# A change to a kernel

A Trainium2 kernel in Tile for eight cores. Each change is traced through the code before it is run; then its result is given, and at the end why.

## The inputs

From the reference program:

~~~python
D_MODEL = 1024
BATCH = 1
SEQ = 1024
DEPTH = 1
PLE_DIM = 256
EPS = 1e-6
GMLP_WIDTH = 1024
GMLP_GROUPS = 4
GMLP_GROUP_DIM = GMLP_WIDTH // GMLP_GROUPS
GMLP_CHUNK = 128
HGRN_HEADS = 8
HGRN_KEY_DIM = 128
HGRN_VAL_DIM = 128
HGRN_FORGET_WIDTH = HGRN_HEADS * HGRN_KEY_DIM
HGRN_WIDTH = HGRN_HEADS * HGRN_VAL_DIM
HGRN_CHUNK = 32
COL_SIZES = (GMLP_WIDTH, GMLP_WIDTH, GMLP_WIDTH, HGRN_FORGET_WIDTH, HGRN_FORGET_WIDTH, HGRN_WIDTH, HGRN_WIDTH, D_MODEL, D_MODEL)
IN_COLS = sum(COL_SIZES)
SPLIT_POINTS = tuple(int(c) for c in np.cumsum(COL_SIZES)[:-1])
kernel_name = "hybrid_gmlp_hgrn2_gated_block"
_first_inputs = setup_float32
_narrow_inputs = setup_float32
~~~

The reference program's inputs, by name, type and shape, before any split over the cores:

~~~text
x: bfloat16 [1, 1024, 1024]
p: bfloat16 [1, 1, 1024, 256]
w_in: bfloat16 [1, 1024, 9216]
gmlp_ln_g: bfloat16 [1, 1024]
gmlp_ln_b: bfloat16 [1, 1024]
gmlp_w_s: bfloat16 [1, 4, 128, 128]
gmlp_b_s: bfloat16 [1, 4, 128]
hgrn_lb_logits: bfloat16 [2, 1024]
hgrn_norm_g: bfloat16 [1, 8, 128]
w_branch_a: bfloat16 [1, 1024, 1024]
w_branch_b: bfloat16 [1, 1024, 1024]
w_out: bfloat16 [1, 1024, 1024]
g_pre: bfloat16 [1, 1024]
g_post: bfloat16 [1, 1024]
w_ple: bfloat16 [1, 256, 1024]
w_ple_gate: bfloat16 [1, 1024, 1024]
b_ple_gate: bfloat16 [1, 1024]
g_ple: bfloat16 [1, 1024]
~~~

## The kernel

This version passes the check below.

~~~python
from concourse import mybir, bass
import concourse.tile as tile
from concourse.libnrt import get_dma_mask_from_physical, logical_to_physical_core_id, PhysicalAddress
BF = mybir.dt.bfloat16
F16 = mybir.dt.float16
F32 = mybir.dt.float32
ACT = mybir.ActivationFunctionType
OP = mybir.AluOpType
AX = ("core_a", "core_b", "hbm")
EPS = 1e-6
FLOOR = 1e-4
POOL = mybir.EngineType.Pool
def input_shard_spec():
    return {
        "x": (None, AX, None),
        "gmlp_ln_g": (None, AX),
        "gmlp_ln_b": (None, AX),
        "gmlp_w_s": (None, ("core_a", "core_b"), None, None),
        "gmlp_b_s": (None, ("core_a", "core_b"), None),
        "hgrn_lb_logits": (None, AX),
        "hgrn_norm_g": (None, AX, None),
    }
def kernel(tc, ins, outs):
    nc = tc.nc
    out = outs[0]
    G = [list(range(8))]
    V, S, P, T, Y = nc.vector, nc.scalar, nc.gpsimd, nc.tensor, nc.sync
    x = ins["x"][0]
    win = ins["w_in"][0].rearrange("(k p) c -> p k c", p=128)
    with (
        tc.sbuf_pool(name="sb", bufs=1) as sb,
        tc.sbuf_pool(name="wk", bufs=2) as wk,
        tc.psum_pool(name="psA", bufs=1) as psA,
        tc.psum_pool(name="psB", bufs=4) as psB,
        tc.psum_pool(name="psC", bufs=3) as psC,
    ):
        def st(shape, dt=BF, name=None, tag=None):
            return sb.tile(shape, dt, name=name, tag=tag or name)
        def wt(shape, dt, name, tag):
            return wk.tile(shape, dt, name=name, tag=tag)
        def pa(shape, dt, name):
            return psA.tile(shape, dt, name=name, tag="a")
        def pb(shape, dt, name):
            return psB.tile(shape, dt, name=name, tag="b")
        def pc(shape, dt, name):
            return psC.tile(shape, dt, name=name, tag="c")
        hT = st([128, 8, 8, 128], BF, "hT")
        r_st = st([128, 8, 16], F32, "r_st")
        r_g = [st([128, 8, 2, 64], F16, f"r_g{w}") for w in range(2)]
        r_ya = [st([128, 8, 64], BF, f"r_ya{w}") for w in range(2)]
        r_ob = [st([128, 8, 64], BF, f"r_ob{w}") for w in range(2)]
        xo = st([128, 1024], BF, "xo")
        r_out = st([128, 8, 1024], BF, "r_out")
        coll = tc.collective(
            replica_groups=G,
            shared_outs=[hT[:], r_st[:], r_g[0][:], r_g[1][:], r_ya[0][:], r_ya[1][:], r_ob[0][:], r_ob[1][:], xo[:], r_out[:]],
            sems=17,
        )
        with coll as cc, tc.manual_schedule():
            xm = st([128, 1024], BF, "xm")
            Y.dma_start(out=xm[:, 0:512], in_=x[:, 0:512])
            S.dma_start(out=xm[:, 512:1024], in_=x[:, 512:1024])
            w = {}
            S.preload_act_table_set("exp_and_others")
            def load_w(name, col, width=128):
                w[name] = st([128, 8, width], BF, "w_" + name)
                Y.dma_start(out=w[name][:], in_=win[:, :, bass.ds(spid * width + col * 1024, width)])
            def cload(shape, src, name, dt=BF, eng=Y):
                t = st(shape, dt, name)
                eng.dma_start(out=t[:], in_=src)
                return t
            gpr = cload([8, 128], ins["g_pre"][0].rearrange("(k p) -> k p", p=128), "gpr", eng=S)
            lbl = cload([128, 2], ins["hgrn_lb_logits"].rearrange("a p -> p a"), "lbl", eng=S)
            zz = st([128, 512], BF, "zz")
            V.memset(zz[:].bitcast(F32), 0.0)
            def warm(widths):
                for n in widths:
                    wps = pc([128, 512], F32, "warm")
                    T.matmul(wps[:, 0:n], zz[:, 0:128], zz[:, 0:n], start=True, stop=True)
            warm([512] * 7)
            nh = st([128, 8], F32, "nh")
            P.memset(nh[:], -0.5)
            ident = st([128, 128], BF, "ident")
            P.memset(ident[:], 1.0)
            P.affine_select(out=ident[:], in_=ident[:], pattern=[[-1, 128]], compare_op=OP.is_equal,
                            fill=0.0, base=0, channel_multiplier=1)
            msk = st([128, 128], BF, "msk")
            P.memset(msk[:], 1.0)
            P.affine_select(out=msk[:], in_=msk[:], pattern=[[1, 128]], compare_op=OP.is_ge,
                            fill=0.0, base=0, channel_multiplier=-1)
            P.memset(msk[0:64, 64:128], 0.0)
            tril = st([128, 128], BF, "tril")
            P.memset(tril[:], 1.0)
            P.affine_select(out=tril[:], in_=tril[:], pattern=[[-1, 128]], compare_op=OP.is_ge,
                            fill=0.0, base=0, channel_multiplier=1)
            def rsq(ap):
                P.tensor_tensor(ap, ap, nh[0:ap.shape[0], 0:ap.shape[-1]], OP.pow)
            ones = st([128, 128], BF, "ones")
            V.memset(ones[:], 1.0)
            onesd = st([128, 128], BF, "onesd")
            V.memset(onesd[:], 1.0 / 128.0)
            ones32 = st([64, 128], F32, "ones32")
            V.memset(ones32[:], 1.0)
            spid = nc.sync.partition_id()
            load_w("f", 4)
            load_w("inp", 5)
            mine = st([128, 8, 128], BF, "mine")
            ssx = st([128, 6], F32, "ssx")
            junk = wt([128, 512], BF, "junk", "qt")
            junk2 = wt([128, 512], BF, "junk2", "za")
            tpg = pa([128, 8], BF, "tpg")
            T.transpose(tpg[:], gpr[:], ident[0:8, 0:8])
            warm([512] * 1)
            for n in range(2):
                c0 = n * 512
                S.activation(junk[:, n * 256:(n + 1) * 256], xm[:, c0:c0 + 256], ACT.Square, scale=1.0 / 32.0,
                             accum_out=ssx[:, n:n + 1])
                V.scalar_tensor_tensor(junk2[:, n * 256:(n + 1) * 256], xm[:, c0 + 256:c0 + 512], 1.0 / 1024.0,
                                       xm[:, c0 + 256:c0 + 512], OP.mult, OP.mult, accum_out=ssx[:, 2 + n:3 + n])
            V.scalar_tensor_tensor(ssx[:, 4:5], ssx[:, 0:1], EPS, ssx[:, 2:3], OP.add, OP.add)
            rx = st([128, 1], F32, "rx")
            V.scalar_tensor_tensor(rx[:], ssx[:, 1:2], ssx[:, 3:4], ssx[:, 4:5], OP.add, OP.add)
            rsq(rx[:])
            gpre = st([128, 8], F32, "gpre")
            V.tensor_copy(gpre[:], tpg[:])
            dgx = st([128, 128], BF, "dgx")
            V.tensor_scalar(dgx[:], ident[:], rx[:], None, OP.mult)
            for n in range(4):
                if n == 0:
                    tps = [pool_([128, 128], F32, "tp0") for pool_ in (pc, pb)]
                else:
                    tp = pc([128, 2, 128], F32, "tp")
                for k in range(2):
                    T.matmul(tps[k][:] if n == 0 else tp[:, k, :], xm[:, (n * 2 + k) * 128:(n * 2 + k + 1) * 128], dgx[:], start=True, stop=True)
                if n == 0:
                    S.activation(mine[:, 1, :], tps[1][:], ACT.Copy, scale=gpre[:, 1:2])
                    V.tensor_scalar(mine[:, 0, :], tps[0][:], gpre[:, 0:1], None, OP.mult)
                else:
                    V.tensor_tensor(mine[:, n * 2:n * 2 + 2, :], tp[:],
                                    gpre[:, n * 2:n * 2 + 2].unsqueeze(2).to_broadcast((128, 2, 128)), OP.mult)
                inc = cc.remote_dma_broadcast_einops(
                    hT[:, :, n * 2:n * 2 + 2, :].rearrange("p r k t -> p r (k t)"),
                    mine[:, n * 2:n * 2 + 2, :].rearrange("p k t -> p (k t)"),
                    remote_sem=cc.sems[11 + n], repeat="R p f -> S p R f")
            kalls = [st([128, 9, 512], BF, f"kall{hf}") for hf in range(2)]
            for ka in kalls:
                P.memset(ka[:, 1:8, :].rearrange("p i c -> p (i c)").bitcast(F32), 0.0)
            pid = nc.partition_id()
            for arm in tc.SwitchCoreId([POOL], n=128):
                me = arm.logical % 8
                base = arm.logical - me
                ph = [logical_to_physical_core_id(base + r, node_id_4=0, trn_type="TRN2") for r in range(8)]
                half = slice((me // 4) * 64, (me // 4) * 64 + 64)
                for i in range(2):
                    to = (me % 4) * 2 + i
                    ad = PhysicalAddress.from_phys(ph[to])
                    cc.remote_dma(xo[half, :], xm[i * 64:(i + 1) * 64, :], remote_sem=cc.sems[5], pid=ad.pnc,
                                  routing_id=ad.rid, dma_engine_mask=get_dma_mask_from_physical(ph[me], ph[to]))
                n_x = sum(bin(get_dma_mask_from_physical(ph[r], ph[me])).count("1") for r in (me // 2, 4 + me // 2))
                cc.wait_inc(cc.sems[5], n_x, acquire=[xo[:]])
            for n in range(4):
                cc.wait_inc(cc.sems[11 + n], inc, acquire=[hT[:, :, n * 2:n * 2 + 2, :]])
            warm([512] * 7)
            w["v"] = st([128, 8, 128], BF, "w_v")
            V.tensor_copy(w["v"][:, 0, 0:1], mine[:, 7, 0:1])
            Y.dma_start(out=w["v"][:], in_=win[:, :, bass.ds(spid * 128 + 1024, 128)])
            hg = cload([128, 1], ins["hgrn_norm_g"].rearrange("a h p -> p (a h)"), "hg")
            lng = cload([128, 1], ins["gmlp_ln_g"].rearrange("a p -> p a"), "lng")
            lnb_b = cload([128, 128], ins["gmlp_ln_b"][0:1, :].to_broadcast((128, 128)), "lnb_b")
            bs_b = cload([128, 128], ins["gmlp_b_s"][0, 0:1, :].to_broadcast((128, 128)), "bs_b")
            ws = cload([128, 128], ins["gmlp_w_s"][0, 0], "ws")
            load_w("u", 0)
            load_w("q", 3)
            load_w("zb", 6)
            load_w("za", 2)
            load_w("gate", 7, 256)
            po = st([128, 256], BF, "po")
            for wv in range(2):
                Y.dma_start(out=po[wv * 64:(wv + 1) * 64, :], in_=ins["p"][0, 0, bass.ds(spid * 64 + wv * 512, 64), :])
            gpostT = cload([128, 8], ins["g_post"][0].rearrange("(k p) -> p k", p=128), "gpostT")
            gpleT = cload([128, 8], ins["g_ple"][0].rearrange("(k p) -> p k", p=128), "gpleT")
            def wfull(name, kk_):
                src = ins[name][0]
                t = st([128, kk_, 1024], BF, name)
                for k in range(kk_):
                    Y.dma_start(out=t[:, k, :], in_=src[k * 128:(k + 1) * 128, :])
                return [t[:, k, :] for k in range(kk_)]
            wpl = wfull("w_ple", 2)
            wba = wfull("w_branch_a", 8)
            wbb = wfull("w_branch_b", 8)
            vbd = st([128, 8, 2, 128], BF, "vbd")
            V.memset(vbd[:].rearrange("p a b c -> p (a b c)").bitcast(F32), 0.0)
            d1 = st([128, 1024], F32, "d1")
            V.memset(d1[:], 0.0)
            ld = st([128, 8], F32, "ld")
            V.tensor_tensor(ld[:, 0:1], lbl[:, 0:1], lbl[:, 1:2], OP.subtract)
            S.activation(ld[:, 1:2], ld[:, 0:1], ACT.Tanh, scale=0.5)
            V.tensor_scalar(ld[:, 2:3], ld[:, 1:2], -0.25, 0.25, OP.mult, OP.add)
            V.tensor_scalar(ld[:, 3:4], ld[:, 1:2], 0.25, 0.75, OP.mult, OP.add)
            qs = 128.0 ** -0.5
            V.tensor_scalar(ld[:, 4:5], ld[:, 2:3], -qs, None, OP.mult)
            V.tensor_scalar(ld[:, 5:6], ld[:, 2:3], qs, None, OP.mult)
            Bc, Ac, nBs, Cs = ld[:, 2:3], ld[:, 3:4], ld[:, 4:5], ld[:, 5:6]
            def hs_(hf):
                return slice(hf * 512, (hf + 1) * 512)
            def hTw(k, hf):
                return hT[:, hf * 4:hf * 4 + 4, k, :]
            def proj_T(wt_, hf, mid=None, at=4):
                ps = pb([128, 512], F32, "pj")
                o3 = ps[:].rearrange("p (r t) -> p r t", r=4)
                for k in range(8):
                    if isinstance(mid, dict):
                        if k in mid:
                            mid[k]()
                    elif k == at and mid is not None:
                        mid()
                    T.matmul(o3, wt_[:, k, :], hTw(k, hf), start=(k == 0), stop=(k == 7))
                return ps
            def proj_tok(wt_, hf):
                ps = pb([128, 4, 128], F32, "pt")
                for i in range(4):
                    for k in range(8):
                        T.matmul(ps[:, i, :], hT[:, hf * 4 + i, k, :], wt_[:, k, :], start=(k == 0), stop=(k == 7))
                return ps
            kk = st([128, 1024], BF, "kk")
            Pc = st([128, 1024], F32, "Pc")
            iP = st([128, 1024], BF, "iP")
            CI = st([128, 128], F32, "CI")
            CE = st([128, 128], F32, "CE")
            cz = st([128, 128], F32, "cz")
            cd = st([128, 128], F32, "cd")
            V.memset(cd[:], 0.0)
            V.memset(CE[:].rearrange("p (c j) -> p c j", j=8)[:, :, 0:1], 1.0)
            vg = st([128, 8, 128], BF, "vg")
            s_st = st([128, 16], F32, "s_st")
            gu = st([128, 1024], BF, "gu")
            Sst = [st([128, 128], F32, "S0", tag="S0")]
            V.memset(Sst[0][:], 0.0)
            def f_kk(hf, th):
                S.activation(kk[:, hs_(hf)], th[:], ACT.Identity, scale=nBs, bias=Cs)
            def f_act(hf, ps):
                th = wt([128, 512], F32, "th", "th")
                S.activation(th[:], ps[:], ACT.Tanh, scale=0.5)
                return th
            def f_chain(hf, th):
                hs = hs_(hf)
                Fg = wt([128, 512], F32, "Fg", "Fg")
                if hf == 0:
                    V.tensor_scalar(Fg[:], th[:], Bc, Ac, OP.mult, OP.add)
                else:
                    S.activation(Fg[:], th[:], ACT.Identity, scale=Bc, bias=Ac)
                V.tensor_scalar(Fg[:], Fg[:], FLOOR, None, OP.max)
                f8 = Fg[:].rearrange("p (b r) -> p b r", r=8)
                d8 = d1[:, hs].rearrange("p (b r) -> p b r", r=8)
                V.tensor_copy(d8[:, :, 0:1], f8[:, :, 0:1])
                V.memset(f8[:, :, 0:1], 0.0)
                V.tensor_tensor_scan(Pc[:, hs], Fg[:], d1[:, hs], 0.0, OP.mult, OP.add)
            def c_ops():
                Bt = Pc[:].rearrange("p (b r) -> p b r", r=8)[:, :, 7]
                z8 = cz[:].rearrange("p (c j) -> p c j", j=8)
                c8 = cd[:].rearrange("p (c j) -> p c j", j=8)
                yield V.tensor_copy(cz[:], Bt)
                yield V.tensor_copy(c8[:, :, 0:1], z8[:, :, 0:1])
                yield V.memset(z8[:, :, 0:1], 0.0)
                yield V.tensor_tensor_scan(CI[:], cz[:], cd[:], 0.0, OP.mult, OP.add)
                yield V.tensor_copy(CE[:].rearrange("p (c j) -> p c j", j=8)[:, :, 1:8],
                                    CI[:].rearrange("p (c j) -> p c j", j=8)[:, :, 0:7])
            def inp_copy(hf, ps):
                S.copy(vbd[0:64, hf * 4:hf * 4 + 4, 0, :], ps[0:64, :, :])
                S.copy(vbd[64:128, hf * 4:hf * 4 + 4, 1, :], ps[64:128, :, :])
            def v_act(hf, ps):
                for i in range(4):
                    ii = hf * 4 + i
                    S.activation(vg[:, ii, :], ps[:, i, :], ACT.Gelu, accum_out=s_st[:, ii:ii + 1])
            def v_sq(hf):
                for i in range(4):
                    ii = hf * 4 + i
                    jk = wt([128, 128], BF, "jkv", "jkv")
                    V.scalar_tensor_tensor(jk[:], vg[:, ii, :], 1.0, vg[:, ii, :], OP.mult, OP.mult,
                                           accum_out=s_st[:, 8 + ii:9 + ii])
            q8 = st([128, 1024], BF, "q8")
            qp = st([128, 1024], BF, "qp")
            sc_sb = st([128, 1024], BF, "sc_sb")
            kT = st([128, 8, 128], BF, "kT")
            zb = st([128, 1024], BF, "zb")
            Sb = []
            def k_chain(hf, levels):
                hs = hs_(hf)
                ka = kalls[hf]
                B4 = Pc[:, hs].rearrange("p (c j r) -> p c j r", j=8, r=8)[:, :, :, 7]
                kb4 = ka[:, 0, :].rearrange("p (c j r) -> p c j r", j=8, r=8)
                for i in levels:
                    if i == 0:
                        V.tensor_tensor(ka[:, 0, :], iP[:, hs], kk[:, hs], OP.mult)
                        for j in range(1, 8):
                            cur = ka[:, j, :].rearrange("p (c j r) -> p c j r", j=8, r=8)
                            P.tensor_copy(cur[:, :, j, :], kb4[:, :, j, :])
                        continue
                    prev = ka[:, i - 1, :].rearrange("p (c j r) -> p c j r", j=8, r=8)
                    cur = ka[:, i, :].rearrange("p (c j r) -> p c j r", j=8, r=8)
                    V.tensor_tensor(cur[:, :, 0:i, :].rearrange("p c j r -> p c (j r)"),
                                    prev[:, :, 0:i, :].rearrange("p c j r -> p c (j r)"),
                                    B4[:, :, i - 1:i].to_broadcast((128, 8, 8 * i)), OP.mult)
            def h_kT(hf):
                tp = pa([128, 4, 128], BF, "tpk")
                for g in range(4):
                    T.transpose(tp[:, g, :], kalls[hf][:, 8, g * 128:(g + 1) * 128], ident[:])
                if hf == 0:
                    V.tensor_copy(kT[:, 0:4, :], tp[:])
                else:
                    S.copy(kT[:, 4:8, :], tp[:])
            def h_up(hf):
                ups = []
                for gp in range(2):
                    up = pc([128, 2, 256], F32, "up")
                    for g in range(2):
                        gg = hf * 4 + gp * 2 + g
                        T.matmul(up[:, g, :], kT[:, gg, :], vbd[:, gg, :, :], start=True, stop=True)
                    ups.append(up)
                return ups
            def h_state(hf, ups, c):
                ci = hf * 8 + c
                Sb.append(st([128, 128], BF, f"Sb{ci}", tag=f"Sb{ci % 8}"))
                S.copy(Sb[ci][:], Sst[ci][:])
                Sst.append(st([128, 128], F32, f"S{ci + 1}", tag=f"S{(ci + 1) % 4}"))
                V.scalar_tensor_tensor(Sst[ci + 1][:], Sst[ci][:], CI[:, ci * 8 + 7:ci * 8 + 8],
                                       ups[c // 4][:, (c // 2) % 2, (c % 2) * 128:(c % 2 + 1) * 128], OP.mult, OP.add)
            def h_q_act(hf, ps):
                qt = wt([128, 512], BF, "qt", "qt")
                S.activation(qt[:], ps[:], ACT.Silu)
                return qt
            def h_q(hf, qt):
                hs = hs_(hf)
                V.tensor_tensor(q8[:, hs], qt[:], Pc[:, hs], OP.mult)
                V.tensor_tensor(qp[:, hs].rearrange("p (b r) -> p b r", r=8),
                                q8[:, hs].rearrange("p (b r) -> p b r", r=8),
                                CE[:, hf * 64:(hf + 1) * 64].unsqueeze(2).to_broadcast((128, 64, 8)), OP.mult)
            def h_score(hf):
                sc = pc([128, 512], F32, "sc")
                for g in range(4):
                    t0 = g * 128
                    q4 = q8[:, hf * 512 + t0:hf * 512 + t0 + 128].rearrange("p (c j r) -> p c j r", j=8, r=8)
                    o4 = sc[:, t0:t0 + 128].rearrange("p (c j r) -> p c j r", j=8, r=8)
                    for i in range(8):
                        T.matmul(o4[:, :, i, :], kalls[hf][:, i, t0:t0 + 128], q4[:, :, i, :], start=True, stop=True)
                return sc
            def h_mask(hf, sc):
                V.tensor_tensor(sc_sb[:, hs_(hf)].rearrange("p (g t) -> p g t", t=128),
                                sc[:].rearrange("p (g t) -> p g t", t=128),
                                msk[:].unsqueeze(1).to_broadcast((128, 4, 128)), OP.mult)
            def h_out(hf):
                op = pc([128, 512], F32, "op")
                for g in range(4):
                    gg = hf * 4 + g
                    for c in range(2):
                        ci = gg * 2 + c
                        lc = g * 128 + c * 64
                        tt = slice(hf * 512 + lc, hf * 512 + lc + 64)
                        T.matmul(op[:, lc:lc + 64], vbd[:, gg, c, :], sc_sb[:, tt], start=True, stop=False)
                        T.matmul(op[:, lc:lc + 64], Sb[ci][:], qp[:, tt], start=False, stop=True)
                osq = wt([128, 512], BF, "osq", "sq")
                S.activation(osq[:], op[:], ACT.Square)
                return op, osq
            def h_ss(hf, osq):
                ss = pa([128, 4], F32, "ss")
                for g in range(4):
                    T.matmul(ss[:, g:g + 1], osq[:, g * 128:(g + 1) * 128], ones[:, 0:1], start=True, stop=True)
                return ss
            def h_rs4(ss):
                rs4 = wt([128, 4], F32, "rs4", "rs4")
                V.tensor_scalar(rs4[:], ss[:], 1.0 / 128, EPS, OP.mult, OP.add)
                rsq(rs4[:])
                return rs4
            def h_t1(hf, op):
                t1 = wt([128, 512], F32, "t1", "th")
                V.scalar_tensor_tensor(t1[:], op[:], hg[:], zb[:, hs_(hf)], OP.mult, OP.mult)
                return t1
            def h_dg(rs4):
                dg = wt([128, 512], BF, "dg", "dg")
                for g in range(4):
                    V.tensor_scalar(dg[:, g * 128:(g + 1) * 128], ident[:], rs4[:, g:g + 1], None, OP.mult)
                return dg
            def h_rs(dg):
                rs = pa([128, 512], F32, "rs")
                T.matmul(rs[:], ones[:], dg[:], start=True, stop=True)
                return rs
            def h_ob(hf, t1, rs):
                V.tensor_tensor(zb[:, hs_(hf)], t1[:], rs[:], OP.mult)
            def h_send(hf):
                return cc.remote_dma_broadcast_einops(r_ob[hf][:], zb[:, hs_(hf)].rearrange("p (s f) -> p s f", s=8),
                                                      remote_sem=cc.sems[1 + hf], rearrange="R p S f -> S p R f")
            tg_st = [st([128, 8, 2, 64], F16, f"tgs{wv}") for wv in range(2)]
            def gate_half(hf, i, mid=None, at=4):
                pg = proj_T(w["gate"][:, :, i * 128:(i + 1) * 128], hf, mid, at)
                S.activation(tg_st[hf][:, :, i, :], pg[:].rearrange("p (s f) -> p s f", f=64), ACT.Tanh, scale=0.5)
            def gate_send(hf):
                return cc.remote_dma_broadcast_einops(
                    r_g[hf][:].rearrange("p r i f -> p r (i f)"), tg_st[hf][:].rearrange("p s i f -> p s (i f)"),
                    remote_sem=cc.sems[(1, 3)[hf]], rearrange="R p S f -> S p R f")
            def gmlp_w():
                wm = st([128, 128], BF, "wm")
                P.tensor_tensor(wm[:], ws[:], tril[:], OP.mult)
                tpw = pa([128, 128], BF, "tpw")
                T.transpose(tpw[:], wm[:], ident[:])
                wT = st([128, 128], BF, "wT")
                S.copy(wT[:], tpw[:])
                return wT
            def gmlp_b(wT):
                bwp = pa([128, 128], F32, "bwp")
                T.matmul(bwp[:], lnb_b[:], wT[:], start=True, stop=False)
                T.matmul(bwp[:], onesd[:], bs_b[:], start=False, stop=True)
                bw = st([128, 128], F32, "bw")
                S.copy(bw[:], bwp[:])
                return bw
            mu = st([128, 8], F32, "mu")
            va = st([128, 8], F32, "va")
            nmr = st([128, 8], F32, "nmr")
            def gmlp_stats():
                lst = st([128, 16], F32, "lst")
                V.tensor_reduce(lst[:], r_st[:].rearrange("p r f -> p f r"), mybir.AxisListType.X, OP.add)
                V.tensor_scalar(mu[:], lst[:, 0:8], 1.0 / 1024, None, OP.mult)
                msq = st([128, 8], F32, "msq")
                V.tensor_tensor(msq[:], mu[:], mu[:], OP.mult)
                V.scalar_tensor_tensor(va[:], lst[:, 8:16], 1.0 / 1024, msq[:], OP.mult, OP.subtract)
                V.tensor_scalar(va[:], va[:], 0.0, EPS, OP.max, OP.add)
                rsq(va[:])
            def gmlp_vn(hf):
                for i in range(hf * 4, hf * 4 + 4):
                    if hf == 0:
                        V.tensor_scalar(vg[:, i, :], vg[:, i, :], mu[:, i:i + 1], va[:, i:i + 1], OP.subtract, OP.mult)
                        continue
                    S.activation(vg[:, i, :], vg[:, i, :], ACT.Identity, scale=va[:, i:i + 1], bias=nmr[:, i:i + 1])
            def za_act(hf, pz):
                za = wt([128, 512], BF, "za", "za")
                S.activation(za[:], pz[:], ACT.Silu)
                return za
            def za_mul(hf, za):
                V.tensor_tensor(gu[:, hs_(hf)], gu[:, hs_(hf)], za[:], OP.mult)
            def gmlp_mm(hf, wT):
                gp = pc([128, 4, 128], F32, "gp")
                for n in range(4):
                    T.matmul(gp[:, n, :], vg[:, hf * 4 + n, :], wT[:], start=True, stop=True)
                return gp
            def gmlp_out(hf, gp, bw):
                hs = hs_(hf)
                gt = wt([128, 4, 128], BF, "gt", "sq")
                V.scalar_tensor_tensor(gt[:], gp[:], lng[:], bw[:].unsqueeze(1).to_broadcast((128, 4, 128)), OP.mult, OP.add)
                V.tensor_tensor(gu[:, hs], gt[:].rearrange("p n t -> p (n t)"), gu[:, hs], OP.mult)
            def gmlp_send(hf):
                hs = hs_(hf)
                return cc.remote_dma_broadcast_einops(r_ya[hf][:], gu[:, hs].rearrange("p (s f) -> p s f", s=8),
                                                      remote_sem=cc.sems[1 + hf], rearrange="R p S f -> S p R f")
            xoT = st([128, 8, 128], BF, "xoT")
            pT = st([128, 2, 128], BF, "pT")
            dgp = st([128, 8, 128], BF, "dgp", tag="xm")
            def own_T():
                tpx = pa([128, 8, 128], BF, "tpx")
                for k in range(8):
                    T.transpose(tpx[:, k, :], xo[:, k * 128:(k + 1) * 128], ident[:])
                S.copy(xoT[:], tpx[:])
            def own_p():
                tpp = pa([128, 2, 128], BF, "tpp")
                for k in range(2):
                    T.transpose(tpp[:, k, :], po[:, k * 128:(k + 1) * 128], ident[:])
                S.copy(pT[:], tpp[:])
            fps = [pb([128, 512], F32, f"fps{hf}") for hf in range(2)]
            ip0 = pb([128, 4, 128], F32, "pt")
            for kp in range(4):
                for hf in range(2):
                    for k in (2 * kp, 2 * kp + 1):
                        T.matmul(fps[hf][:].rearrange("p (r t) -> p r t", r=4), w["f"][:, k, :], hTw(k, hf),
                                 start=(k == 0), stop=(k == 7))
                for i, k in [(i, k) for k_ in {0: (), 1: (0,), 2: (1,), 3: (2, 3)}[kp] for i in range(4) for k in (2 * k_, 2 * k_ + 1)]:
                        T.matmul(ip0[:, i, :], hT[:, i, k, :], w["inp"][:, k, :], start=(k == 0 and i == 0), stop=(k == 7 and i == 3))
            th0 = f_act(0, fps[0])
            th1 = f_act(1, fps[1])
            f_chain(0, th0)
            f_chain(1, th1)
            f_kk(0, th0)
            S.preload_act_table_set("natural_log_exp_and_others")
            def inv_P(hf):
                S.activation(d1[:, hs_(hf)], Pc[:, hs_(hf)], ACT.Ln)
                S.activation(iP[:, hs_(hf)], d1[:, hs_(hf)], ACT.Exp, scale=-1.0)
            inv_P(0)
            ip1 = proj_tok(w["inp"], 1)
            inp_copy(0, ip0)
            inv_P(1)
            inp_copy(1, ip1)
            f_kk(1, th1)
            S.preload_act_table_set("gelu_and_others")
            fill = c_ops()
            for lv in range(9):
                k_chain(0, range(lv, lv + 1))
                next(fill, None)
            v0 = proj_tok(w["v"], 0)
            v1 = proj_tok(w["v"], 1)
            u0 = proj_T(w["u"], 0)
            box = {}
            def mid_up0():
                box["up0"] = h_up(0)
            u1 = proj_T(w["u"], 1, {2: lambda: h_kT(0), 7: mid_up0})
            ups0 = box["up0"]
            v_act(0, v0)
            v_act(1, v1)
            S.activation(gu[:, 0:512], u0[:], ACT.Gelu)
            S.activation(gu[:, 512:1024], u1[:], ACT.Gelu)
            S.preload_act_table_set("silu_and_others")
            k_chain(1, range(0, 4))
            pq0 = proj_T(w["q"], 0)
            for c in range(2):
                h_state(0, ups0, c)
                k_chain(1, range(4 + c, 5 + c))
            qt0 = h_q_act(0, pq0)
            for c in range(2, 4):
                h_state(0, ups0, c)
                k_chain(1, range(4 + c, 5 + c))
            h_q(0, qt0)
            def mid_w():
                box["wT"] = gmlp_w()
            def mid_b():
                box["bw"] = gmlp_b(box["wT"])
            pq1 = proj_T(w["q"], 1, {2: mid_w, 6: mid_b})
            wT, bw = box["wT"], box["bw"]
            for c in range(4, 8):
                h_state(0, ups0, c)
            sc0 = h_score(0)
            k_chain(1, range(8, 9))
            qt1 = h_q_act(1, pq1)
            h_mask(0, sc0)
            pz0 = proj_T(w["zb"], 0)
            S.activation(zb[:, 0:512], pz0[:], ACT.Silu)
            h_q(1, qt1)
            own_T()
            op0, osq0 = h_out(0)
            v_sq(0)
            v_sq(1)
            inc_st = cc.remote_dma_broadcast_einops(r_st[:], s_st[:], remote_sem=cc.sems[0], repeat="R p f -> S p R f")
            def mid_ss0():
                box["ss0"] = h_ss(0, osq0)
            pz1 = proj_T(w["zb"], 1, {3: lambda: h_kT(1), 7: mid_ss0})
            t10 = h_t1(0, op0)
            rs40 = h_rs4(box["ss0"])
            S.activation(zb[:, 512:1024], pz1[:], ACT.Silu)
            ups1 = h_up(1)
            sc1 = h_score(1)
            for c in range(0, 3):
                h_state(1, ups1, c)
            dg0 = h_dg(rs40)
            def mid_rs0():
                box["rs0"] = h_rs(dg0)
            pza0 = proj_T(w["za"], 0, mid_rs0)
            h_state(1, ups1, 3)
            h_mask(1, sc1)
            h_state(1, ups1, 4)
            h_ob(0, t10, box["rs0"])
            inc_ob = h_send(0)
            for c in range(5, 8):
                h_state(1, ups1, c)
            cc.wait_inc(cc.sems[0], inc_st, acquire=[r_st[:]])
            gmlp_stats()
            za0 = za_act(0, pza0)
            pza1 = proj_T(w["za"], 1)
            op1, osq1 = h_out(1)
            za1 = za_act(1, pza1)
            t11 = h_t1(1, op1)
            za_mul(0, za0)
            def mid_ss1():
                box["ss1"] = h_ss(1, osq1)
            def mid_rs1():
                box["rs1"] = h_rs(dg1)
            gate_half(0, 0, mid_ss1)
            rs41 = h_rs4(box["ss1"])
            V.scalar_tensor_tensor(nmr[:], mu[:], -1.0, va[:], OP.mult, OP.mult)
            gmlp_vn(0)
            dg1 = h_dg(rs41)
            gmlp_vn(1)
            gate_half(0, 1)
            gp0 = gmlp_mm(0, wT)
            inc_g = gate_send(0)
            gmlp_out(0, gp0, bw)
            inc_ya = gmlp_send(0)
            gate_half(1, 0, mid_rs1, 2)
            gp1 = gmlp_mm(1, wT)
            h_ob(1, t11, box["rs1"])
            inc_ob = h_send(1)
            za_mul(1, za1)
            gmlp_out(1, gp1, bw)
            inc_ya = gmlp_send(1)
            gate_half(1, 1, own_p, 4)
            inc_g = gate_send(1)
            for j in range(8):
                P.tensor_scalar(dgp[:, j, :], ident[:], gpleT[:, j:j + 1], None, OP.mult)
            cc.wait_inc(cc.sems[1], inc_ob + inc_ya + inc_g, acquire=[r_ob[0][:], r_ya[0][:], r_g[0][:]])
            cc.wait_inc(cc.sems[2], inc_ob + inc_ya, acquire=[r_ob[1][:], r_ya[1][:]])
            cc.wait_inc(cc.sems[3], inc_g, acquire=[r_g[1][:]])
            wo = []
            for k, n in enumerate(("f", "inp", "v", "u", "q", "zb", "za", "gate")):
                wo.append(st([128, 1024], BF, f"wo{k}", tag="w_" + n))
                Y.dma_start(out=wo[k][:], in_=ins["w_out"][0, k * 128:(k + 1) * 128, :])
            bpg = st([128, 1024], BF, "bpg", tag="kk")
            Y.dma_start(out=bpg[:], in_=ins["b_ple_gate"][0:1, :].to_broadcast((128, 1024)))
            wg_t = st([128, 8, 8, 128], BF, "wg", tag="hT")
            wg = [wg_t[:, k, :, :].rearrange("p a b -> p (a b)") for k in range(8)]
            for k in range(8):
                Y.dma_start(out=wg[k], in_=ins["w_ple_gate"][0, k * 128:(k + 1) * 128, :])
            def mm64(ps, wt_, rhs, js, bias=None):
                for j in js:
                    o = ps[:, j % ps.shape[1], :]
                    if bias is not None:
                        T.matmul(o, bias[:, j * 128:(j + 1) * 128], onesd[:, 0:64], start=True, stop=False)
                    for k in range(8):
                        T.matmul(o, wt_[k][:, j * 128:(j + 1) * 128], rhs[:, k, :],
                                 start=(k == 0 and bias is None), stop=(k == 7))
            J = range(8)
            sqh = st([128, 4, 64], BF, "sqh")
            def p64(name):
                return pb([128, 8, 64], F32, name)
            def h64(name):
                return [pb([128, 4, 64], F32, f"{name}{h}") for h in range(2)]
            def g16(wv):
                return r_g[wv][:].rearrange("p r i f -> p (r i) f")
            HJ = (slice(0, 4), slice(4, 8))
            def jr(h):
                return range(h * 4, h * 4 + 4)
            def stage_a1(wv):
                pya = p64("pya")
                mm64(pya, wba, r_ya[wv], J)
                ma = wt([128, 8, 64], BF, "ma", "qt")
                V.scalar_tensor_tensor(ma[:], g16(wv)[:, 0:8, :], 1.0, pya[:], OP.add, OP.mult)
                return ma
            def a2_tiles():
                return (h64("pyb"), wt([128, 8, 64], BF, "mb", "za"), wt([128, 8, 64], BF, "mg", "dg"))
            def a2_post(wv, ma, tiles, h, mid=None):
                pyb, mb, mg = tiles
                js = HJ[h]
                V.scalar_tensor_tensor(mb[:, js, :], g16(wv)[:, 8 + h * 4:12 + h * 4, :], 1.0, pyb[h][:], OP.add, OP.mult)
                if mid is not None:
                    mid()
                V.tensor_tensor(mg[:, js, :], ma[:, js, :], mb[:, js, :], OP.add)
            def b_tiles():
                return wt([128, 8, 64], BF, "sq", "sq"), wt([128, 8, 64], F32, "og", "Fg")
            def b_sq(t, pout, h):
                js = HJ[h]
                S.activation(t[0][:, js, :], pout[h][:], ACT.Square, scale=0.5 / 32.0)
            def b_og(t, pout, h):
                V.tensor_tensor(t[1][:, HJ[h], :], pout[h][:], gpostT[:, HJ[h]].unsqueeze(2).to_broadcast((128, 4, 64)), OP.mult)
            def ssum(sq, n, js=range(8), ss=None):
                if ss is None:
                    ss = pa([64, 1], F32, "ss" + n)
                for j in js:
                    T.matmul(ss[:], sq[:, j, :], ones[:, 0:1], start=(j == 0), stop=(j == sq.shape[1] - 1))
                return ss
            def b_r(wv, ss):
                rr = wt([64, 1], F32, "rr", "rr")
                V.tensor_scalar(rr[:], ss[:], 4.0, 4.0 * EPS, OP.mult, OP.add)
                rsq(rr[:])
                return rr
            def b_d(rr):
                d64 = wt([64, 64], F32, "d64", "d64")
                V.tensor_scalar(d64[:], ident[0:64, 0:64], rr[:], None, OP.mult)
                return d64
            def b_R(d64):
                R = pa([128, 64], F32, "R")
                T.matmul(R[:], ones32[:], d64[:], start=True, stop=True)
                return R
            def b_x1(wv, og, R, parts=(slice(0, 8),), mid=None):
                ogb = wt([128, 8, 64], BF, "ogb", "sq")
                x1T = wt([128, 8, 64], BF, "x1T", "x1T")
                for js in parts:
                    V.tensor_tensor(ogb[:, js, :], og[:, js, :],
                                    R[:].unsqueeze(1).to_broadcast((128, js.stop - js.start, 64)), OP.mult)
                    if mid is not None and js.stop == 8:
                        mid()
                    V.tensor_tensor(x1T[:, js, :], ogb[:, js, :], xoT[:, js, wv * 64:(wv + 1) * 64], OP.add)
                return x1T
            def c_tiles():
                return (wt([128, 8, 64], BF, "tg", "tg"), wt([128, 8, 64], BF, "eg", "eg"), wt([128, 8, 64], BF, "sq2", "sq"))
            QJ = (slice(0, 4), slice(4, 6), slice(6, 8))
            def c_tanh(t, pg, h, J_=HJ):
                S.activation(t[0][:, J_[h], :], pg[h][:], ACT.Tanh, scale=0.5)
            def c_eg(wv, t, h, J_=HJ):
                js = J_[h]
                V.scalar_tensor_tensor(t[1][:, js, :], t[0][:, js, :], 1.0, eh[:, js, wv * 64:(wv + 1) * 64], OP.add, OP.mult)
            def c_sq(t, h, J_=HJ):
                S.activation(t[2][:, J_[h], :], t[1][:, J_[h], :], ACT.Square, scale=1.0 / 32.0)
            def c_px(x1T, pools):
                pxs = []
                for n in range(2):
                    px = pools[n]([64, 4, 128], F32, "px")
                    for j in range(4):
                        T.matmul(px[:, j, :], x1T[:, n * 4 + j, :], ident[:], start=True, stop=True)
                    pxs.append(px)
                return pxs
            def c_x1k(pxs, x1k, ns):
                for n in ns:
                    S.copy(x1k[:, n * 512:(n + 1) * 512], pxs[n][:].rearrange("p j c -> p (j c)"))
            def c_pe(eg, pool, ns=(0, 1)):
                pes = []
                for n in ns:
                    pe = pool([64, 4, 128], F32, "pe")
                    for j in range(4):
                        T.matmul(pe[:, j, :], eg[:, n * 4 + j, :], dgp[:, n * 4 + j, :], start=True, stop=True)
                    pes.append(pe)
                return pes
            def c_r(ss):
                r2 = wt([64, 1], F32, "r2", "r2")
                V.tensor_scalar(r2[:], ss[:], EPS, None, OP.add)
                rsq(r2[:])
                return r2
            CP = ((0, 256, 512, 768, 1024), (0, 256, 512, 768, 1024))
            SP_ = ((4, 6, 7, 8), (9, 10, 15, 16))
            def c_fo(wv, pes, r2, x1k, ns):
                fo = r_out[wv * 64:(wv + 1) * 64, 0, :]
                wd = 256
                for n in ns:
                    c0 = n * wd
                    V.scalar_tensor_tensor(fo[:, c0:c0 + wd],
                                           pes[c0 // 512][:].rearrange("p j c -> p (j c)")[:, c0 % 512:c0 % 512 + wd], r2[:],
                                           x1k[:, c0:c0 + wd], OP.mult, OP.add)
                return fo
            def gather(wv, fo):
                for arm in tc.SwitchCoreId([POOL], n=128):
                    me = arm.logical % 8
                    base = arm.logical - me
                    ph = [logical_to_physical_core_id(base + r, node_id_4=0, trn_type="TRN2") for r in range(8)]
                    pa0 = PhysicalAddress.from_phys(ph[0])
                    mask = get_dma_mask_from_physical(ph[me], ph[0])
                    n = sum(bin(get_dma_mask_from_physical(ph[r], ph[0])).count("1") for r in range(1, 8))
                    sem = [cc.sems[i] for i in SP_[wv]]
                    for c0 in range(0, 1024 if me else 0, 256):
                        cs = slice(c0, c0 + 256)
                        h = min(c0 // 256, len(sem) - 1)
                        cc.remote_dma(r_out[wv * 64:(wv + 1) * 64, me, cs], fo[:, cs], remote_sem=sem[h],
                                      pid=pa0.pnc, routing_id=pa0.rid, dma_engine_mask=mask)
                    if me == 0:
                        for h in range(len(sem)):
                            cs = slice(CP[wv][h], CP[wv][h + 1])
                            cc.wait_inc(sem[h], n * (CP[wv][h + 1] - CP[wv][h]) // 256, acquire=[r_out[wv * 64:(wv + 1) * 64, 1:8, cs]])
            def store(wv):
                dst = out[0, wv * 512:(wv + 1) * 512, :].rearrange("(r p) d -> p r d", p=64)
                for h in range(len(SP_[wv])):
                    cs = slice(CP[wv][h], CP[wv][h + 1])
                    r0 = 1 if wv == 1 and h < 3 else 0
                    Y.dma_start(out=dst[:, r0:, cs], in_=r_out[wv * 64:(wv + 1) * 64, r0:, cs])
            eh = st([128, 8, 128], BF, "eh")
            def e_proj(ns):
                for n in ns:
                    ep = pc([128, 4, 128], F32, "ep")
                    for j in range(4):
                        c0 = (n * 4 + j) * 128
                        for k in range(2):
                            T.matmul(ep[:, j, :], wpl[k][:, c0:c0 + 128], pT[:, k, :], start=(k == 0), stop=(k == 1))
                    S.activation(eh[:, n * 4:n * 4 + 4, :], ep[:], ACT.Copy, scale=0.5)
            ma0 = stage_a1(0)
            tx = (p64("pyb0"), wt([128, 8, 64], BF, "mb", "za"), wt([128, 8, 64], BF, "mg", "dg"))
            mm64(tx[0], wbb, r_ob[0], J)
            V.scalar_tensor_tensor(tx[1][:], g16(0)[:, 8:16, :], 1.0, tx[0][:], OP.add, OP.mult)
            V.tensor_tensor(tx[2][:], ma0[:], tx[1][:], OP.add)
            mg0 = tx[2]
            ma1 = stage_a1(1)
            po0 = h64("po0")
            tb0 = b_tiles()
            for h in range(2):
                mm64(po0[h], wo, mg0, jr(h))
                b_sq(tb0, po0, h)
                b_og(tb0, po0, h)
            ta = a2_tiles()
            P.tensor_tensor(sqh[:], tb0[0][:, 0:4, :], tb0[0][:, 4:8, :], OP.add)
            mm64(ta[0][0], wbb, r_ob[1], jr(0))
            a2_post(1, ma1, ta, 0)
            mm64(ta[0][1], wbb, r_ob[1], range(4, 6))
            ss0 = ssum(sqh, "0", range(4))
            rr0 = b_r(0, ss0)
            mm64(ta[0][1], wbb, r_ob[1], range(6, 8))
            box["d"] = None
            a2_post(1, ma1, ta, 1, lambda: box.update(d=b_d(rr0)))
            d640 = box["d"]
            mg1 = ta[2]
            e_proj((0,))
            e_proj((1,))
            po1 = h64("po1")
            tb1 = b_tiles()
            R0 = b_R(d640)
            x1T0 = b_x1(0, tb0[1], R0)
            mm64(po1[0], wo, mg1, range(0, 4))
            b_sq(tb1, po1, 0)
            b_og(tb1, po1, 0)
            mm64(po1[1], wo, mg1, jr(1))
            b_sq(tb1, po1, 1)
            b_og(tb1, po1, 1)
            pg0 = h64("pg0")
            tc0 = c_tiles()
            mm64(pg0[0], wg, x1T0, range(0, 2), bias=bpg)
            ss1 = ssum(tb1[0], "1")
            pxs0 = c_px(x1T0, (pc, pc))
            d641 = b_d(b_r(1, ss1))
            mm64(pg0[0], wg, x1T0, range(2, 4), bias=bpg)
            x1k0 = wt([64, 1024], BF, "x1k", "x1k")
            c_x1k(pxs0, x1k0, (0,))
            c_tanh(tc0, pg0, 0)
            mm64(pg0[1], wg, x1T0, range(4, 6), bias=bpg)
            R1 = b_R(d641)
            c_eg(0, tc0, 0)
            mm64(pg0[1], wg, x1T0, range(6, 8), bias=bpg)
            c_sq(tc0, 0)
            c_x1k(pxs0, x1k0, (1,))
            c_tanh(tc0, pg0, 1)
            x1T1 = b_x1(1, tb1[1], R1, HJ, lambda: c_eg(0, tc0, 1))
            c_sq(tc0, 1)
            pg1 = [pb([128, 4, 64], F32, "pg10"), pb([128, 2, 64], F32, "pg11"), pb([128, 2, 64], F32, "pg12")]
            tc1 = c_tiles()
            for j in range(4):
                T.matmul(pg1[0][:, j, :], bpg[:, j * 128:(j + 1) * 128], onesd[:, 0:64], start=(j == 0), stop=False)
            for kh in range(2):
                for j in range(4):
                    for k in range(kh * 4, kh * 4 + 4):
                        T.matmul(pg1[0][:, j, :], wg[k][:, j * 128:(j + 1) * 128], x1T1[:, k, :],
                                 start=False, stop=(k == 7 and j == 3))
                    if kh == 1 and j == 0:
                        s20 = ssum(tc0[2], "20")
                        r20 = c_r(s20)
                        pes0 = c_pe(tc0[1], pc)
            c_tanh(tc1, pg1, 0, QJ)
            fo0 = c_fo(0, pes0, r20, x1k0, (0,))
            c_eg(1, tc1, 0, QJ)
            c_sq(tc1, 0, QJ)
            c_fo(0, pes0, r20, x1k0, (1,))
            mm64(pg1[1], wg, x1T1, range(4, 6), bias=bpg)
            c_tanh(tc1, pg1, 1, QJ)
            mm64(pg1[2], wg, x1T1, range(6, 8), bias=bpg)
            c_eg(1, tc1, 1, QJ)
            c_tanh(tc1, pg1, 2, QJ)
            c_sq(tc1, 1, QJ)
            c_fo(0, pes0, r20, x1k0, (2,))
            c_eg(1, tc1, 2, QJ)
            c_fo(0, pes0, r20, x1k0, (3,))
            c_sq(tc1, 2, QJ)
            pxs1 = c_px(x1T1, (pc, pb))
            gather(0, fo0)
            with tc.If(pid == 0):
                store(0)
            pes1 = c_pe(tc1[1], pb, (0,))
            s21 = ssum(tc1[2], "21")
            pes1 += c_pe(tc1[1], pb, (1,))
            r21 = c_r(s21)
            x1k1 = wt([64, 1024], BF, "x1k", "x1k")
            c_x1k(pxs1, x1k1, range(2))
            fo1 = c_fo(1, pes1, r21, x1k1, range(4))
            gather(1, fo1)
            with tc.If(pid == 0):
                S.dma_start(out=out[0, 512:576, 0:768], in_=r_out[64:128, 0, 0:768])
                store(1)
~~~

## The check

Each version is built for the chip and then run in the instruction-level simulator with its race detector on. The run must end, and the outputs must be finite and agree with the reference within bounds. A version can fail by a data race, a semaphore race, a deadlock, NaN or inf, wrong values, a read of memory that it has not written, or a refusal by the build. The simulator fills memory that was never written with NaN and refuses most reads of bytes that still belong to an earlier tile. Tile gives a tile its slot at its first write; tiles of one tag take their slots in the order in which the code first writes them, while other ready work may be reordered; a deadlock over slots is found when the kernel is built.

## Change 1, to the kernel above

~~~diff
--- before.py
+++ after.py
@@ -669,9 +669,9 @@
                 for js in parts:
                     V.tensor_tensor(ogb[:, js, :], og[:, js, :],
                                     R[:].unsqueeze(1).to_broadcast((128, js.stop - js.start, 64)), OP.mult)
-                    if mid is not None and js.stop == 8:
+                    V.tensor_tensor(x1T[:, js, :], ogb[:, js, :], xoT[:, js, wv * 64:(wv + 1) * 64], OP.add)
+                    if mid is not None and js.stop == 4:
                         mid()
-                    V.tensor_tensor(x1T[:, js, :], ogb[:, js, :], xoT[:, js, wv * 64:(wv + 1) * 64], OP.add)
                 return x1T
             def c_tiles():
                 return (wt([128, 8, 64], BF, "tg", "tg"), wt([128, 8, 64], BF, "eg", "eg"), wt([128, 8, 64], BF, "sq2", "sq"))
@@ -796,16 +796,14 @@
             d641 = b_d(b_r(1, ss1))
             mm64(pg0[0], wg, x1T0, range(2, 4), bias=bpg)
             x1k0 = wt([64, 1024], BF, "x1k", "x1k")
-            c_x1k(pxs0, x1k0, (0,))
+            c_x1k(pxs0, x1k0, (0, 1))
             c_tanh(tc0, pg0, 0)
-            mm64(pg0[1], wg, x1T0, range(4, 6), bias=bpg)
             R1 = b_R(d641)
-            c_eg(0, tc0, 0)
-            mm64(pg0[1], wg, x1T0, range(6, 8), bias=bpg)
+            mm64(pg0[1], wg, x1T0, range(4, 8), bias=bpg)
+            x1T1 = b_x1(1, tb1[1], R1, HJ, lambda: c_eg(0, tc0, 0))
             c_sq(tc0, 0)
-            c_x1k(pxs0, x1k0, (1,))
             c_tanh(tc0, pg0, 1)
-            x1T1 = b_x1(1, tb1[1], R1, HJ, lambda: c_eg(0, tc0, 1))
+            c_eg(0, tc0, 1)
             c_sq(tc0, 1)
             pg1 = [pb([128, 4, 64], F32, "pg10"), pb([128, 2, 64], F32, "pg11"), pb([128, 2, 64], F32, "pg12")]
             tc1 = c_tiles()
@@ -816,16 +814,16 @@
                     for k in range(kh * 4, kh * 4 + 4):
                         T.matmul(pg1[0][:, j, :], wg[k][:, j * 128:(j + 1) * 128], x1T1[:, k, :],
                                  start=False, stop=(k == 7 and j == 3))
-                    if kh == 1 and j == 0:
-                        s20 = ssum(tc0[2], "20")
-                        r20 = c_r(s20)
-                        pes0 = c_pe(tc0[1], pc)
             c_tanh(tc1, pg1, 0, QJ)
+            mm64(pg1[1], wg, x1T1, range(4, 5), bias=bpg)
+            s20 = ssum(tc0[2], "20")
+            r20 = c_r(s20)
+            pes0 = c_pe(tc0[1], pc)
             fo0 = c_fo(0, pes0, r20, x1k0, (0,))
             c_eg(1, tc1, 0, QJ)
             c_sq(tc1, 0, QJ)
             c_fo(0, pes0, r20, x1k0, (1,))
-            mm64(pg1[1], wg, x1T1, range(4, 6), bias=bpg)
+            mm64(pg1[1], wg, x1T1, range(5, 6), bias=bpg)
             c_tanh(tc1, pg1, 1, QJ)
             mm64(pg1[2], wg, x1T1, range(6, 8), bias=bpg)
             c_eg(1, tc1, 1, QJ)
~~~

### Trace

**Step 1. The hunks.**
- Hunk 1, `b_x1`: the `x1T` add moves ahead of the `mid` call, and the trigger changes from `js.stop == 8` to `js.stop == 4`. It touches `ogb` (tag `sq`), `x1T` (tag `x1T`) and `R` (psA).
- Hunk 2: `c_x1k` becomes one call with `(0, 1)`. The two pg0[1] matmul calls merge into `range(4, 8)`. `b_x1(1, …)` moves ahead of `c_sq(tc0, 0)` and carries `c_eg(0, tc0, 0)` as its callback. `c_eg(0, tc0, 1)` becomes a plain call. Tags `sq`, `x1k`, `x1T`, `tg`, `eg`, `a`, `b` and `c` are among those involved.
- Hunk 3: the `s20`, `r20`, `pes0` block leaves the pg1[0] loop and now follows `c_tanh(tc1, pg1, 0, QJ)` and a new `mm64(pg1[1], …, range(4, 5))`. The remaining pg1[1] call becomes `range(5, 6)`.

**Step 2. Does `mid` still run exactly once?** The call `b_x1(0, tb0[1], R0)` uses `parts=(slice(0, 8),)` with `mid=None`, so nothing is called there. The call for wave 1 passes `HJ`, which is 0:4 then 4:8. On the first trip `js.stop` is 4 and `c_eg(0, tc0, 0)` is issued. On the second it is 8 and nothing is issued. The old callback was half 1. That half is now `c_eg(0, tc0, 1)` after `c_tanh(tc0, pg0, 1)`. Columns 0:4 and 4:8 of `eg` are therefore each written once, before `ssum(tc0[2], "20")` and `c_pe(tc0[1], pc)`.

**Step 3. Is every operand written before its first read?** The callback reads `t[0][:, 0:4, :]`, written by `c_tanh(tc0, pg0, 0)`, which precedes `b_x1(1, …)` in the code. That tanh reads pg0[0], whose j = 0,1 and j = 2,3 come from the two earlier `mm64` calls. `eh` comes from `e_proj`. `c_sq(tc0, 0)` reads eg 0:4 after the callback. `c_tanh(tc0, pg0, 1)` reads pg0[1] after `range(4, 8)`, whose slots `j % 4` are 0, 1, 2, 3, so all four are filled. `c_sq(tc0, 1)` follows its `c_eg`. `x1k0` columns 0:512 and 512:1024 are written by the merged call from `pxs0[0]` and `pxs0[1]`, both produced by `c_px`. All readers have writers.

**Step 4. Tag `sq`, two slots: does the changed order of first writes lock up?** The old order from wave 0 is sq(tb0), ogb of wave 0, sq(tb1), sq2(tc0), ogb of wave 1, sq2(tc1). The new one swaps the fourth and fifth.
- sq(tb0) takes slot A and is last read by the `sqh` add.
- ogb of wave 0 takes slot B and is last read by the `x1T0` add.
- sq(tb1) takes A and is last read by `ssum(tb1[0], "1")`.
- ogb of wave 1 needs one slot. B is free once `x1T0` exists, and `x1T0` is needed for pg0 anyway.
- sq2(tc0), first written by `c_sq(tc0, 0)`, takes the other. A is free after ss1, and ss1 precedes R1 through `d641`, which the callback's predecessors already need.
- sq2(tc1), first written by `c_sq(tc1, 0, QJ)`, needs ogb of wave 1 released. Its last reader is the second `x1T1` add, which is ahead of pg1 altogether.

No release waits on a later first write, so the swap is harmless.

**Step 5. Cross-engine order around `b_x1(1)`: is there a cycle?** In code order the queues are:
- PE: pg0[0] j0–1, ss1, px, pg0[0] j2–3, R1, pg0[1] j4–7, then pg1[0].
- ACT: x1k copy 0, copy 1, tanh half 0, square half 0, tanh half 1, square half 1.
- DVE: b_r, b_d, ogb 0:4, x1T 0:4, eg half 0, ogb 4:8, x1T 4:8, eg half 1.

ACT's tanh half 0 needs only pg0[0]. DVE's ogb needs R1, which needs `d641`, which comes from ss1. eg half 0 needs tanh half 0. Square half 0 needs eg half 0. Tanh half 1 needs pg0[1], which needs `x1T0`, `wg`, `bpg` and `onesd`. pg1[0] needs both halves of `x1T1`, and of the ACT work listed those need nothing beyond tanh half 0. Every edge points backward in the listing, so there is no cycle.

**Step 6. psA, one slot.** First writes run ss0, R0, ss1, R1, s20, s21. R1 replaces ss1 after `b_r` has read it. s20 replaces R1, whose last reader is the ogb 4:8 multiply. On PE, s20 now comes after pg1[0] and j = 4 of pg1[1], all of which need that `x1T1` half already. The release always comes before.

**Step 7. psC, three slots.** The order is ep, ep, px0, px1, pe0, pe1, and later px of wave 1. px1 needs an ep released by the `eh` activation. pe0 needs the other ep. pe1 needs px0, released by x1k copy 0. The later px needs px1, released by copy 1, which is now earlier than before. Moving `c_pe` later removes no release that the intervening instructions need: pg1[1] lives in psB and `c_tanh(tc1, pg1, 0, QJ)` needs only pg1[0].

**Step 8. psB, four slots.** The order is po1[0], po1[1], pg0[0], pg0[1], pg1[0], pg1[1], pg1[2], px of wave 1. pg1[0] takes a slot after `b_og`/`b_sq` of po1[0], pg1[1] one after those of po1[1]. Both are issued ahead of pg0's consumers on DVE and ACT. pg1[2] waits for tanh half 0 of wave 0 and px for tanh half 1, both already issued. The order itself is unaltered.

**Step 9. Splitting pg1[1]: do the accumulation bits survive?** pg1[1] has shape [128, 2, 64]. j = 4 gives index 0: the bias matmul has `start=True`, then k = 0..7 with stop at 7. j = 5 gives index 1: its bias again has `start=True`. By the Trainium skill's PSUM page, `first_mm` clears bits over the whole bank, not data, so index 0 keeps its finished sum and nothing adds to it later. The s20 and pe matmuls between the two lie in other pools' banks. `c_tanh(tc1, pg1, 1, QJ)` comes after `range(5, 6)` and reads both.

For pg1[0] the bias of j = 0 alone starts, j = 1..3 land on clear bits and overwrite, and all later matmuls add. Taking the s20 block out of the loop interrupts nothing, and the last stop is still at k == 7, j == 3. Sums are intact.

**Step 10. Tail of wave 0.** `r20` and `pes0` are defined before `c_fo(0, …, (0,))`. The indices of `c_fo` cover 0, 1, 2, 3 as before. DVE now has `c_r` before `c_fo`, waiting for PE's s20, which waits for ACT's square half 1; ACT issued that ahead of tanh of pg1[0]. `gather(0, fo0)` and its semaphores are untouched, and its source is still fully written first. No wait was removed and no semaphore was reused.

**Step 11. Operand rules.** No access pattern is new. DVE's multiply still has one PSUM input (`R`), the add has two SBUF inputs starting at partition 0, and the x1k copies are the old ones. No new tile is made, so space is the same.

**Step 12. Weighing.** The riskiest change is the early ogb of wave 1 against sq2(tc0) in the two-slot tag `sq`. `ss1 = ssum(tb1[0], "1")` closes it by freeing a slot before R1 can exist. The second risk, `start=True` on j = 5 in the bank of j = 4, is closed by j = 4 having finished. No fault stands, so the forecast is that the check will be passed.

Verdict before the run: it passes the check (chance of passing: 95 in 100).

### Result

The version passed the check.

## Why change 1 passed

A near version read memory that it had not written, or went out of bounds:

~~~text
concourse.bass_interp.WorkerFailure: Worker process crashed during simulation: 1 (exit code 1), 2 (exit code 1), 3 (exit code 1), 4 (exit code 1), 5 (exit code 1), 7 (exit code 1), 8 (exit code 1)
Worker 1 raised RuntimeError: Attempt to read data for sbuf tensor tg_1881 (id: 171) accessed memory that's uninitialized
(The other workers' errors are in this exception's `raised`, and on stderr.)
~~~

From that version to this one:

~~~diff
--- before.py
+++ after.py
@@ -802,7 +802,7 @@
             mm64(pg0[1], wg, x1T0, range(4, 8), bias=bpg)
             x1T1 = b_x1(1, tb1[1], R1, HJ, lambda: c_eg(0, tc0, 0))
-            c_eg(0, tc0, 1)
             c_sq(tc0, 0)
             c_tanh(tc0, pg0, 1)
+            c_eg(0, tc0, 1)
             c_sq(tc0, 1)
             pg1 = [pb([128, 4, 64], F32, "pg10"), pb([128, 2, 64], F32, "pg11"), pb([128, 2, 64], F32, "pg12")]
~~~

The place most easily broken is the second half of `tg`. The old code ran `c_eg(0, tc0, 1)` as the callback of `b_x1(1, ...)`, after `c_tanh(tc0, pg0, 1)`. This change issues `b_x1(1, ...)` before that tanh, so half 1 can no longer be used there.

Two lines keep it right. The callback becomes `lambda: c_eg(0, tc0, 0)`, whose input `c_tanh(tc0, pg0, 0)` is already issued. And `c_eg(0, tc0, 1)` stands after `c_tanh(tc0, pg0, 1)`, which writes `t[0][:, 4:8, :]`.

The near version differs only in that line's place: there `c_eg(0, tc0, 1)` came before `c_sq(tc0, 0)` and before the tanh. Tile takes dependencies from the order in which accesses are traced, so that read had no earlier writer of columns 4:8 to wait for. The message names the tile, `tg_1881`, as uninitialized; it names no instruction, but only `c_eg` reads `t[0]` and this call is the only moved line, so the read was this `c_eg`.

The rest holds as well: the `sq` slots free in the new order of first writes, and `pg1[1]` finishes j = 4 before j = 5 starts.

The trace in hindsight. The forecast was right. Step 3 decided it, with `c_tanh(tc0, pg0, 1)` ahead of `c_eg(0, tc0, 1)` already noted in step 2; the near version's run confirms that this order matters.

Step 6's list "First writes run ss0, R0, ss1, R1, s20, s21" is the tail only, since psA's one tag also holds earlier tiles such as `tpg`, `tpk` and `tpp`; for the part that the change touches it is right. Step 11's "the add has two SBUF inputs starting at partition 0" holds for `x1T`.

Step 12 named the `sq` swap as riskiest, whereas the near version broke on `tg`. The pass settles the doubts over slots at the build and over the split of `pg1[1]` in the simulator; chip behaviour was not run.

To carry over. When a callback that consumes one half of a tile is moved ahead of the write of that half, check that the half it now takes is already written in code order and that the other half's reader stands after its own writer.
